# A change to a kernel

A Trainium2 kernel in Tile. Each change is traced through the code before it is run; then its result is given, and at the end why.

## The inputs

From the reference program:

~~~python
D_MODEL = 1024
BATCH = 1
SEQ = 256
DEPTH = 1
ATTN_HEADS = 8
HEAD_DIM = D_MODEL // 16
ATTN_WIDTH = ATTN_HEADS * HEAD_DIM
ROPE_DIM = HEAD_DIM // 4
ROPE_THETA = 500000.0
MOBA_BLOCK = 256
MOBA_TOP_K = 3
QUERY_CHUNK = 64
POOL_WINDOWS = (2, 4, 8, 16)
POOL_GROUPS = len(POOL_WINDOWS)
POOL_WIDTH = D_MODEL // 2
POOL_GROUP_DIM = POOL_WIDTH // POOL_GROUPS
N_BRANCHES = 2
IN_WIDTH = 3 * ATTN_WIDTH + POOL_WIDTH + N_BRANCHES * D_MODEL
D_FF = 2816
CONV_WIDTH = 3
EPS = 1e-6
NEG_INF = -1e30
kernel_name = "hybrid_moba_pool_convffn"
_drawn_inputs = setup_inputs
def setup_inputs(seed: int = 0) -> dict:
    key = jax.random.key(seed)
    ks = jax.random.split(key, 17)
    L = DEPTH
    f32 = jnp.float32
    def nrm(k, shape, scale):
        return jax.random.normal(k, shape, f32) * scale
    return {
        "x": nrm(ks[0], (BATCH, SEQ, D_MODEL), 1.0),
        "norm_mix_g": 1.0 + nrm(ks[1], (L, D_MODEL), 0.02),
        "w_in": nrm(ks[2], (L, D_MODEL, IN_WIDTH), D_MODEL ** -0.5),
        "b_gate": nrm(ks[3], (L, N_BRANCHES * D_MODEL), 0.1),
        "q_norm_g": 1.0 + nrm(ks[4], (L, HEAD_DIM), 0.02),
        "k_norm_g": 1.0 + nrm(ks[5], (L, HEAD_DIM), 0.02),
        "w_pool": nrm(ks[6], (L, POOL_GROUPS, POOL_GROUP_DIM, POOL_GROUP_DIM), POOL_GROUP_DIM ** -0.5),
        "pool_scale": 1.0 + nrm(ks[7], (L, POOL_WIDTH), 0.1),
        "w_branch_attn": nrm(ks[8], (L, ATTN_WIDTH, D_MODEL), ATTN_WIDTH ** -0.5),
        "w_branch_pool": nrm(ks[9], (L, POOL_WIDTH, D_MODEL), POOL_WIDTH ** -0.5),
        "w_out": nrm(ks[10], (L, D_MODEL, D_MODEL), D_MODEL ** -0.5),
        "norm_ffn_g": 1.0 + nrm(ks[11], (L, D_MODEL), 0.02),
        "w_up": nrm(ks[12], (L, D_MODEL, 2 * D_FF), D_MODEL ** -0.5),
        "conv_w": nrm(ks[13], (L, CONV_WIDTH, 2 * D_FF), CONV_WIDTH ** -0.5),
        "conv_b": nrm(ks[14], (L, 2 * D_FF), 0.02),
        "w_down": nrm(ks[15], (L, D_FF, D_MODEL), D_FF ** -0.5),
    }
def setup_inputs(seed=0):
    import zlib
    import numpy as np
    out = dict(_drawn_inputs(seed))
    spreads = {}
    factors = {'norm_mix_g': 4.839,
     'b_gate': 3.091,
     'q_norm_g': 8.0,
     'k_norm_g': 8.0,
     'norm_ffn_g': 4.003,
     'conv_b': 4.211}
    for name, (base, spread) in spreads.items():
        noise = np.random.default_rng([zlib.crc32(name.encode()), seed]).standard_normal(out[name].shape)
        drawn = base * np.exp(spread * noise) if base else spread * noise
        out[name] = __import__('jax').numpy.asarray(drawn.astype(out[name].dtype))
    for name, factor in factors.items():
        out[name] = (out[name] * factor).astype(out[name].dtype)
    return out
~~~

## The kernel

This version passes the check below. Lines that stand in the diff are not repeated here, as marked.

~~~python
from contextlib import ExitStack
import concourse.bass as bass
import concourse.tile as tile
from concourse import mybir
from concourse.masks import make_identity
from concourse._compat import with_exitstack
F32 = mybir.dt.float32
F32R = mybir.dt.float32r
AF = mybir.ActivationFunctionType
ALU = mybir.AluOpType
AX = mybir.AxisListType
P = 128
S = 256
NT = S // P
D = 1024
KD = D // P
H = 8
DH = 64
AW = H * DH
KA = AW // P
PW = 512
NG = 4
WINDOWS = (2, 4, 8, 16)
FF = 2816
KF = FF // P
ROPE = 16
HALF = ROPE // 2
EPS = 1e-6
NEG = -1e30
CH = 2048
C_FFN = 0
C_BG = C_FFN + KD
C_PS = C_BG + 2 * KD
C_CW = C_PS + NG
C_CB = C_CW + 3 * 2 * KF
C_QG = C_CB + 2 * KF
C_KG = C_QG + DH
C_COS = C_KG + DH
# ... lines 39 to 44 stand in the diff
    nc = tc.nc
    const = ctx.enter_context(tc.tile_pool(name="const", bufs=1))
    raw_p = ctx.enter_context(tc.tile_pool(name="raw", bufs=4))
    whi_p = ctx.enter_context(tc.tile_pool(name="whi", bufs=4))
    wlo_p = ctx.enter_context(tc.tile_pool(name="wlo", bufs=4))
# ... lines 50 to 93 stand in the diff
    nc.gpsimd.memset(mask, 0.0)
    nc.gpsimd.affine_select(out=mask[:, 1:3, :], in_=mask[:, 1:3, :], compare_op=ALU.is_ge, fill=NEG,
                            base=0, pattern=[[0, 2], [-1, P]], channel_multiplier=1)
# ... lines 97 to 155 stand in the diff
        q2 = tmp.tile([P, H, DH], F32, tag="q2", bufs=1, name=f"q2_{name}{t}")
        nc.scalar.activation(q2, p3, AF.Square, scale=r)
        nc.vector.scalar_tensor_tensor(qg, p3, r, g, ALU.mult, ALU.mult)
        ss = tmp.tile([P, H], F32, tag="ss", name=f"ss_{name}{t}")
        nc.vector.tensor_reduce(ss, q2, axis=AX.X, op=ALU.add)
# ... lines 161 to 177 stand in the diff
        flat = qg.rearrange("p h d -> p (h d)")
# ... lines 179 to 196 stand in the diff
        for k in range(KD):
            sl = slice(k * 256 + c * P, k * 256 + (c + 1) * P)
            mm3(ps[:, 0:S], (hi[:, sl], lo[:, sl]), (xhi[:, k, :], xlo[:, k, :]), k == 0, k == KD - 1)
        return ps
    poolh = act.tile([P, NG, S], F32R, tag="poolh", name="poolh")
    pooll = act.tile([P, NG, S], F32R, tag="pooll", name="pooll")
    PAD = 16
    def pool_group(g, ps):
        w = WINDOWS[g]
        u = tmp.tile([P, PAD + S], F32, tag="pu", name=f"pu{g}")
        nc.gpsimd.memset(u[:, 0:PAD], 0.0)
        nc.vector.tensor_tensor(u[:, PAD:], ps[:, 0:S], R1, ALU.mult)
        cur, step = u, 1
        while step < w:
            nxt = tmp.tile([P, PAD + S], F32, tag=f"pw{step % 3}", bufs=2, name=f"pw{g}_{step}")
# ... lines 212 to 240 stand in the diff
            rows = slice(j * DH, (j + 1) * DH)
            nc.tensor.matmul(ps[:, j, 0:S], qT[rows, hp, P:S], kT[rows, hp, :], start=True, stop=True)
            nc.tensor.matmul(ps[:, j, S:S + P], qT[rows, hp, 0:P], kT[rows, hp, 0:P], start=True, stop=True)
        sm = tmp.tile([P, 2, 3 * P], F32, tag="sm", name=f"sm{hp}")
        nc.vector.tensor_tensor(sm, ps[:, :, 0:3 * P],
                                mask.rearrange("p a b -> p (a b)")[:, None, :].to_broadcast([P, 2, 3 * P]), ALU.add)
        mx = tmp.tile([P, 2, 2], F32, tag="mx", name=f"mx{hp}")
        nc.vector.tensor_reduce(mx[:, 1, :], sm[:, :, 0:S], axis=AX.X, op=ALU.max)
        nc.vector.tensor_reduce(mx[:, 0, :], sm[:, :, S:3 * P], axis=AX.X, op=ALU.max)
        nc.vector.tensor_scalar(mx, mx, -(DH ** -0.5), None, op0=ALU.mult)
# ... lines 251 to 269 stand in the diff
            h = 2 * hp + j
            cs = slice(h * DH, (h + 1) * DH)
            nc.tensor.matmul(pov[:, 0, j, :], pT[:, j, S:3 * P], vn[:, 0, cs], start=True, stop=True)
            nc.tensor.matmul(pov[:, 1, j, :], pT[:, j, 0:P], vn[:, 0, cs], start=True, stop=False)
# ... lines 274 to 309 stand in the diff
        for k in range(4):
# ... lines 311 to 406 stand in the diff
def _layout(np, x, norm_mix_g, w_in, b_gate, q_norm_g, k_norm_g, w_pool, pool_scale, w_branch_attn,
            w_branch_pool, w_out, norm_ffn_g, w_up, conv_w, conv_b, w_down):
    def cols(v):
        return v.reshape(-1, P).T
    def every(v):
        return np.broadcast_to(v.reshape(1, -1), (P, v.size))
    w_in = w_in[0]
    wqkv = _tiles(np, w_in[:, :3 * AW], 512).reshape(3, P, 2, CH).transpose(0, 2, 1, 3).reshape(6, P, CH)
    wpg = _tiles(np, w_in[:, 3 * AW:], 256).reshape(-1, P, CH)
    up = w_up[0].reshape(D, 2, KF, P).transpose(0, 2, 1, 3).reshape(D, 2 * FF)
    f = np.float32
    inv = np.power(f(500000.0), -(np.arange(HALF, dtype=f) / f(HALF))).astype(f)
    ang = np.arange(S, dtype=f)[:, None] * inv[None, :]
    cos, sin = np.cos(ang).astype(f), np.sin(ang).astype(f)
    cc = np.concatenate([cos, cos], 1).reshape(NT, P, ROPE).transpose(1, 0, 2).reshape(P, -1)
    ss = np.concatenate([-sin, sin], 1).reshape(NT, P, ROPE).transpose(1, 0, 2).reshape(P, -1)
    par = np.concatenate([cols(norm_ffn_g[0]), cols(b_gate[0]), cols(pool_scale[0]),
                          cols(conv_w[0]), cols(conv_b[0]),
                          every(q_norm_g[0]), every(k_norm_g[0]), cc, ss], axis=1)
    return {
        "xT": x[0].T.reshape(KD, P, S).transpose(1, 0, 2),
        "gmix": cols(norm_mix_g[0]),
        "par": par,
        "wqkv": wqkv,
        "wpg": wpg,
        "wpool": w_pool[0].transpose(1, 0, 2).reshape(P, NG * P),
        "wba": _tiles(np, w_branch_attn[0], 512).reshape(2, P, CH),
        "wbp": _tiles(np, w_branch_pool[0], 512).reshape(2, P, CH),
        "wout": _tiles(np, w_out[0], 256).reshape(4, P, CH),
        "wup": _tiles(np, up, 256).reshape(KF, P, CH),
        "wdn": w_down[0].reshape(KF // 2, 2, P, D).transpose(0, 2, 1, 3).reshape(KF // 2, P, CH),
    }
def kernel(**inputs):
    import numpy as np
    import concourse.bacc as bacc
    from concourse.bass_utils import run_bass_kernel_spmd
    nc = bacc.Bacc("TRN2", target_bir_lowering=False, num_devices=1)
    arrays, args = {}, []
    for name, a in _layout(np, **{k: np.asarray(v) for k, v in inputs.items()}).items():
        a = np.ascontiguousarray(a)
        arrays[f"in_{name}"] = a
        args.append(nc.dram_tensor(f"in_{name}", a.shape, mybir.dt.from_np(a.dtype), kind="ExternalInput").ap())
    args.append(nc.dram_tensor("out_T", (P, KD, S), F32, kind="ExternalOutput").ap())
    with tile.TileContext(nc) as tc:
        hybrid_layer_kernel(tc, *args)
    r = run_bass_kernel_spmd(nc, [arrays], core_ids=[0])
    got = r.results[0]["out_T"]
    return np.ascontiguousarray(got.transpose(2, 1, 0).reshape(1, S, D))
~~~

## The check

Each version is built for the chip and then run in the instruction-level simulator with its race detector on. The run must end, and the outputs must be finite and agree with the reference within bounds. A version can fail by a data race, a semaphore race, a deadlock, NaN or inf, wrong values, a read of memory that it has not written, or a refusal by the build. The simulator fills memory that was never written with NaN and refuses most reads of bytes that still belong to an earlier tile. Tile gives a tile its slot at its first write; tiles of one tag take their slots in the order in which the code first writes them, while other ready work may be reordered; a deadlock over slots is found when the kernel is built.

## Change 1, to the kernel above

~~~diff
--- before.py
+++ after.py
@@ -39,6 +39,7 @@
 C_SIN = C_COS + NT * ROPE
 C_END = C_SIN + NT * ROPE
 LAG = 3
+WARM = 12
 @with_exitstack
 def hybrid_layer_kernel(ctx: ExitStack, tc: tile.TileContext, xT_d, gmix_d, par_d, wqkv_d, wpg_d,
                         wpool_d, wba_d, wbp_d, wout_d, wup_d, wdn_d, out_d):
@@ -50,44 +51,100 @@
     act = ctx.enter_context(tc.tile_pool(name="act", bufs=1))
     mm = ctx.enter_context(tc.tile_pool(name="mm", bufs=4, space=bass.MemoryType.PSUM))
     ps2 = ctx.enter_context(tc.tile_pool(name="ps2", bufs=2, space=bass.MemoryType.PSUM))
+    mixer = ExitStack()
+    tmp = mixer.enter_context(tc.tile_pool(name="tmp", bufs=2))
     def bank(name):
         return mm.tile([P, 512], F32, tag="mm", name=name)
-    def split(hi, lo, src, scale=None):
+    def high(hi, src, scale=1.0):
+        nc.scalar.activation(hi, src, AF.Copy, scale=scale)
+    def low(lo, hi, src, scale=None):
         if scale is None:
-            nc.scalar.activation(hi, src, AF.Copy)
             nc.vector.tensor_tensor(lo, src, hi.bitcast(F32), ALU.subtract)
         else:
-            nc.scalar.activation(hi, src, AF.Copy, scale=scale)
             nc.vector.scalar_tensor_tensor(lo, src, scale, hi.bitcast(F32), ALU.mult, ALU.subtract)
-    def weights(src, name, parts=1, shape=None, n=CH):
-        raw = raw_p.tile([P, CH], F32, tag="raw", name=f"raw_{name}")
-        hi = whi_p.tile([P, CH], F32R, tag="whi", name=f"hi_{name}")
-        lo = wlo_p.tile([P, CH], F32R, tag="wlo", name=f"lo_{name}")
-        step = n // parts
-        for i in range(parts):
-            sl = slice(i * step, (i + 1) * step)
-            nc.sync.dma_start(out=raw[:, sl], in_=src[:, sl])
-        for i in range(parts):
-            sl = slice(i * step, (i + 1) * step)
-            split(hi[:, sl], lo[:, sl], raw[:, sl])
-        return hi, lo
     def mm3(out, st, mv, start, stop, **kw):
         (sh, sl), (mh, ml) = st, mv
         nc.tensor.matmul(out, sh, mh, start=start, stop=False, **kw)
         nc.tensor.matmul(out, sh, ml, start=False, stop=False, **kw)
         nc.tensor.matmul(out, sl, mh, start=False, stop=stop, **kw)
-    mixer = ExitStack()
-    tmp = mixer.enter_context(tc.tile_pool(name="tmp", bufs=2))
+    order = [("q", wqkv_d[c]) for c in range(2)] + [("k", wqkv_d[2 + c]) for c in range(2)]
+    order += [("v", wqkv_d[4 + c]) for c in range(2)] + [("p", wpg_d[c]) for c in range(2)]
+    order += [("g", wpg_d[2 + c]) for c in range(KD)] + [("pool", wpool_d)]
+    order += [("bp", wbp_d[c]) for c in range(2)] + [("ba", wba_d[c]) for c in range(2)]
+    order += [("o", wout_d[c]) for c in range(4)]
+    for i in range(KF):
+        order.append(("up", wup_d[i]))
+        if i >= LAG and (i - LAG) % 2 == 0:
+            order.append(("dn", wdn_d[(i - LAG) // 2]))
+    order += [("dn", wdn_d[c]) for c in range((KF - LAG + 1) // 2, KF // 2)]
+    raws, his, los = {}, {}, {}
+    loaded = [0]
+    def load(parts=1, between=None):
+        c = loaded[0]
+        if c == len(order):
+            return
+        loaded[0] += 1
+        name, src = order[c]
+        n = src.shape[-1]
+        raws[c] = raw_p.tile([P, CH], F32, tag="raw", name=f"raw_{name}{c}")
+        cuts = [i * n // parts for i in range(parts + 1)] if isinstance(parts, int) else parts
+        for i in range(len(cuts) - 1):
+            if between:
+                between(i)
+            nc.sync.dma_start(out=raws[c][:, cuts[i]:cuts[i + 1]], in_=src[:, cuts[i]:cuts[i + 1]])
+    pieces = []
+    for c, (name, src) in enumerate(order):
+        n, parts = src.shape[-1], 4 if name == "q" else 2 if src.shape[-1] == CH else 1
+        pieces += [(c, slice(i * n // parts, (i + 1) * n // parts), i == 0, i == parts - 1) for i in range(parts)]
+    at = [0, 0]
+    def next_high():
+        if at[0] < len(pieces):
+            c, sl, first, _ = pieces[at[0]]
+            at[0] += 1
+            if first:
+                his[c] = whi_p.tile([P, CH], F32R, tag="whi", name=f"hi_{order[c][0]}{c}")
+                los[c] = wlo_p.tile([P, CH], F32R, tag="wlo", name=f"lo_{order[c][0]}{c}")
+            high(his[c][:, sl], raws[c][:, sl])
+    def next_low():
+        if at[1] < at[0]:
+            c, sl, _, last = pieces[at[1]]
+            at[1] += 1
+            low(los[c][:, sl], his[c][:, sl], raws[c][:, sl])
+            if last:
+                load()
+    def ahead():
+        next_high()
+        next_low()
+    used = [0]
+    def chunk(name):
+        c = used[0]
+        used[0] += 1
+        assert order[c][0] == name and all(p[0] > c for p in pieces[at[1]:]), (name, order[c][0])
+        return his[c], los[c]
+    ones = const.tile([P, P], F32, name="ones")
+    nc.vector.memset(ones, 1.0)
     gmix = const.tile([P, KD], F32, name="gmix")
     nc.scalar.dma_start(out=gmix, in_=gmix_d)
     xT = act.tile([P, KD, S], F32, name="xT")
     xhi = act.tile([P, KD, S], F32R, tag="xhi", name="xhi")
     xlo = act.tile([P, KD, S], F32R, tag="xlo", name="xlo")
     par = const.tile([P, C_END], F32, name="par")
+    scrap = const.tile([P, 1], F32, name="scrap")
+    nc.scalar.activation(scrap, ones[:, 0:1], AF.Copy)
+    XC = ([0, 512, 1024, 2048], [0, 1024, 2048])
+    for c in range(2):
+        def with_x(i):
+            sl = slice(4 * c + XC[c][i] // 512, 4 * c + XC[c][i + 1] // 512)
+            nc.sync.dma_start(out=xT[:, sl, :], in_=xT_d[:, sl, :])
+        load(XC[c], with_x)
+    nc.scalar.dma_start(out=par, in_=par_d)
+    load(2)
+    load()
+    warm = bank("ps_warm")
+    for i in range(WARM):
+        nc.tensor.matmul(warm[:, 0:P], ones, ones, start=True, stop=True)
     ident = const.tile([P, P], F32, name="ident")
     make_identity(nc, ident)
-    ones = const.tile([P, P], F32, name="ones")
-    nc.gpsimd.memset(ones, 1.0)
     mhalf = const.tile([P, H], F32, name="mhalf")
     nc.gpsimd.memset(mhalf, -0.5)
     mask = const.tile([P, 3, P], F32, name="mask")
@@ -97,59 +154,50 @@
     rcnt = const.tile([P, 16], F32, name="rcnt")
     nc.gpsimd.iota(rcnt, pattern=[[1, 16]], base=1, channel_multiplier=0,
                    allow_small_or_imprecise_dtypes=True)
+    ssum = tmp.tile([P, S], F32, tag="ssum", bufs=1, name="ssum")
+    for k in range(KD):
+        high(xhi[:, k, :], xT[:, k, :], gmix[:, k:k + 1])
+        low(xlo[:, k, :], xhi[:, k, :], xT[:, k, :], gmix[:, k:k + 1])
+        ahead()
+        if k == 0:
+            nc.gpsimd.tensor_tensor(ssum, xT[:, 0, :], xT[:, 0, :], ALU.mult)
+        else:
+            s1 = tmp.tile([P, S], F32, tag="pl", name=f"s1_{k}")
+            nc.gpsimd.tensor_tensor(s1, xT[:, k, :], xT[:, k, :], ALU.mult)
+            nc.gpsimd.tensor_tensor(ssum, ssum, s1, ALU.add)
     nc.vector.reciprocal(rcnt, rcnt)
-    raws = []
-    for c in range(2):
-        raw = raw_p.tile([P, CH], F32, tag="raw", name=f"raw_q{c}")
-        raws.append(raw)
-        for h in range(2):
-            k = 4 * c + 2 * h
-            nc.sync.dma_start(out=xT[:, k:k + 2, :], in_=xT_d[:, k:k + 2, :])
-            nc.sync.dma_start(out=raw[:, h * 1024:(h + 1) * 1024], in_=wqkv_d[c, :, h * 1024:(h + 1) * 1024])
-    nc.scalar.dma_start(out=par, in_=par_d)
-    wq = []
-    for c in range(2):
-        hi = whi_p.tile([P, CH], F32R, tag="whi", name=f"hi_q{c}")
-        lo = wlo_p.tile([P, CH], F32R, tag="wlo", name=f"lo_q{c}")
-        for h in range(4):
-            k = 4 * c + h
-            split(xhi[:, k, :], xlo[:, k, :], xT[:, k, :], gmix[:, k:k + 1])
-            sl = slice(h * 512, (h + 1) * 512)
-            split(hi[:, sl], lo[:, sl], raws[c][:, sl])
-        wq.append((hi, lo))
-    sq = act.tile([P, 2 * KD, S], F32, tag="gates", name="sq")
-    nc.scalar.activation(sq[:, 0:KD], xT, AF.Square)
-    for n in (4, 2, 1):
-        nc.gpsimd.tensor_tensor(sq[:, 0:n], sq[:, 0:n], sq[:, n:2 * n], ALU.add)
     R1 = const.tile([P, S], F32, name="R1")
-    rtok = const.tile([P, NT], F32, name="rtok")
-    def statistics(ss, rtok, R, name):
-        pr = bank(f"ps_{name}")
+    rtok1 = const.tile([P, NT], F32, name="rtok1")
+    R2 = const.tile([P, S], F32, name="R2")
+    rtok2 = const.tile([P, NT], F32, name="rtok2")
+    diag = const.tile([P, NT, P], F32, name="diag")
+    def token_rms(pr, ss, rtok, name):
         for t in range(NT):
             nc.tensor.matmul(pr[:, t:t + 1], ss[:, t * P:(t + 1) * P], ones[:, 0:1], start=True, stop=True)
         v = const.tile([P, NT], F32, name=f"var_{name}")
         nc.vector.tensor_scalar(v, pr[:, 0:NT], 1.0 / D, EPS, op0=ALU.mult, op1=ALU.add)
         nc.gpsimd.tensor_tensor(rtok, v, mhalf[:, 0:NT], ALU.pow)
-        diag = const.tile([P, NT, P], F32, name=f"diag_{name}")
         for t in range(NT):
             nc.vector.tensor_scalar(diag[:, t, :], ident, rtok[:, t:t + 1], None, op0=ALU.mult)
-        pb = bank(f"ps_{name}b")
-        nc.tensor.matmul(pb[:, 0:S], ones, diag.rearrange("p t c -> p (t c)"), start=True, stop=True)
-        nc.vector.tensor_copy(R, pb[:, 0:S])
+    def spread_rms(pb, R):
+        nc.tensor.matmul(pb, ones, diag.rearrange("p t c -> p (t c)"), start=True, stop=True)
+        nc.vector.tensor_copy(R, pb)
     qkT = act.tile([P, 2, KA, S], F32, tag="qk", name="qkT")
     qT, kT = qkT[:, 0], qkT[:, 1]
     vn = act.tile([P, 2 * NT, AW], F32, tag="v", name="vn")
-    def project(w, name):
+    def project(name, hook):
         pt = [bank(f"ps_{name}{t}") for t in range(NT)]
         for k in range(KD):
-            hi, lo = w[k // 4]
+            if k % 4 == 0:
+                hi, lo = chunk(name)
             sl = slice((k % 4) * 512, (k % 4 + 1) * 512)
             for t in range(NT):
                 ts = slice(t * P, (t + 1) * P)
                 mm3(pt[t], (xhi[:, k, ts], xlo[:, k, ts]), (hi[:, sl], lo[:, sl]), k == 0, k == KD - 1)
+            hook(k)
         return pt
-    def norm_rope(pt, t, gcol, dst, name):
-        r = rtok[:, t:t + 1]
+    def norm_evacuate(pt, t, gcol, name):
+        r = rtok1[:, t:t + 1]
         g = par[:, None, gcol:gcol + DH].to_broadcast([P, H, DH])
         p3 = pt.rearrange("p (h d) -> p h d", d=DH)
         qg = tmp.tile([P, H, DH], F32, tag="qg", name=f"qg_{name}{t}")
@@ -161,17 +209,17 @@
         nc.vector.tensor_scalar(ss, ss, 1.0 / DH, EPS, op0=ALU.mult, op1=ALU.add)
         rh = tmp.tile([P, H], F32, tag="rh", name=f"rh_{name}{t}")
         nc.gpsimd.tensor_tensor(rh, ss, mhalf[:, 0:H], ALU.pow)
-        nc.vector.tensor_tensor(qg, qg, rh[:, :, None].to_broadcast([P, H, DH]), ALU.mult)
+        nc.gpsimd.tensor_tensor(qg, qg, rh[:, :, None].to_broadcast([P, H, DH]), ALU.mult)
         cos = par[:, None, C_COS + t * ROPE:C_COS + (t + 1) * ROPE].to_broadcast([P, H, ROPE])
         sin = par[:, None, C_SIN + t * ROPE:C_SIN + (t + 1) * ROPE]
         ta = tmp.tile([P, H, ROPE], F32, tag="ropea", name=f"ra_{name}{t}")
         tb = tmp.tile([P, H, ROPE], F32, tag="ropeb", name=f"rb_{name}{t}")
-        nc.vector.tensor_tensor(ta, qg[:, :, 0:ROPE], cos, ALU.mult)
-        nc.vector.tensor_tensor(tb[:, :, 0:HALF], qg[:, :, HALF:ROPE],
+        nc.gpsimd.tensor_tensor(ta, qg[:, :, 0:ROPE], cos, ALU.mult)
+        nc.gpsimd.tensor_tensor(tb[:, :, 0:HALF], qg[:, :, HALF:ROPE],
                                 sin[:, :, 0:HALF].to_broadcast([P, H, HALF]), ALU.mult)
-        nc.vector.tensor_tensor(tb[:, :, HALF:ROPE], qg[:, :, 0:HALF],
+        nc.gpsimd.tensor_tensor(tb[:, :, HALF:ROPE], qg[:, :, 0:HALF],
                                 sin[:, :, HALF:ROPE].to_broadcast([P, H, HALF]), ALU.mult)
-        nc.vector.tensor_tensor(qg[:, :, 0:ROPE], ta, tb, ALU.add)
+        nc.gpsimd.tensor_tensor(qg[:, :, 0:ROPE], ta, tb, ALU.add)
         return qg
     def to_heads(qg, t, dst, name):
         pq = bank(f"ps_t{name}{t}")
@@ -179,18 +227,47 @@
         for j in range(KA):
             nc.tensor.transpose(pq[:, j * P:(j + 1) * P], flat[:, j * P:(j + 1) * P], ident)
         nc.scalar.activation(dst[:, :, t * P:(t + 1) * P], pq.rearrange("p (j c) -> p j c", c=P), AF.Copy)
-    ptq = project(wq, "q")
-    statistics(sq[:, 0], rtok, R1, "n1")
-    wk = [weights(wqkv_d[2 + c], f"k{c}", parts=2) for c in range(2)]
-    qg = [norm_rope(ptq[t], t, C_QG, qT, "q") for t in range(NT)]
-    ptk = project(wk, "k")
-    wv = [weights(wqkv_d[4 + c], f"v{c}") for c in range(2)]
+    def on_q(k):
+        if k in (1, 3):
+            next_high()
+            if k == 3:
+                next_low()
+        elif k % 2 == 1:
+            ahead()
+    def on_k(k):
+        if k == 0:
+            pr = bank("ps_n1")
+            token_rms(pr, ssum, rtok1, "n1")
+            for t in range(NT):
+                qg.append(norm_evacuate(ptq[t], t, C_QG, "q"))
+        if k % 2 == 1:
+            ahead()
+        if k == 5:
+            spread_rms(bank("ps_n1b")[:, 0:S], R1)
+    def on_v(k):
+        if k % 2 == 1:
+            ahead()
+        if k == 1:
+            for t in range(NT):
+                kg.append(norm_evacuate(ptk[t], t, C_KG, "k"))
+    qg, kg = [], []
+    ptq = project("q", on_q)
+    ptk = project("k", on_k)
+    for t in range(NT):
+        pass
+    ptv = project("v", on_v)
+    for t in range(NT):
+        nc.scalar.activation(vn[:, t, :], ptv[t], AF.Copy, scale=rtok1[:, t:t + 1])
     for t in range(NT):
         to_heads(qg[t], t, qT, "q")
-    kg = [norm_rope(ptk[t], t, C_KG, kT, "k") for t in range(NT)]
-    ptv = project(wv, "v")
-    for t in range(NT):
-        nc.scalar.activation(vn[:, t, :], ptv[t], AF.Copy, scale=rtok[:, t:t + 1])
+    due = {}
+    clock = [0]
+    def later(n, fn, *args):
+        due.setdefault(clock[0] + n, []).append((fn, args))
+    def tick():
+        clock[0] += 1
+        for fn, args in due.pop(clock[0], []):
+            fn(*args)
     def feature_tile(w, c, name):
         hi, lo = w
         ps = bank(f"ps_{name}")
@@ -212,29 +289,29 @@
             nc.gpsimd.tensor_copy(nxt[:, 0:step], cur[:, 0:step])
             nc.gpsimd.tensor_tensor(nxt[:, step:], cur[:, step:], cur[:, 0:PAD + S - step], ALU.add)
             cur, step = nxt, 2 * step
+        later(2, pool_mean, g, u, cur)
+    def pool_mean(g, u, cur):
+        w = WINDOWS[g]
         pl = tmp.tile([P, S], F32, tag="pl", name=f"pl{g}")
         nc.vector.scalar_tensor_tensor(pl, cur[:, PAD:], 1.0 / w, u[:, PAD:], ALU.mult, ALU.subtract)
         fix = tmp.tile([P, 16], F32, tag="fix", name=f"fix{g}")
         nc.vector.tensor_tensor(fix[:, 0:w - 1], cur[:, PAD:PAD + w - 1], rcnt[:, 0:w - 1], ALU.mult)
         nc.vector.tensor_tensor(pl[:, 0:w - 1], fix[:, 0:w - 1], u[:, PAD:PAD + w - 1], ALU.subtract)
-        split(poolh[:, g, :], pooll[:, g, :], pl)
+        high(poolh[:, g, :], pl)
+        later(1, low, pooll[:, g, :], poolh[:, g, :], pl)
     for b in range(2):
-        w = weights(wpg_d[b], f"p{b}")
+        w = chunk("p")
         for c in range(2):
-            pool_group(2 * b + c, feature_tile(w, c, f"u{b}{c}"))
+            ps = feature_tile(w, c, f"u{b}{c}")
+            tick()
+            ahead()
+            pool_group(2 * b + c, ps)
         if b == 0:
             for t in range(NT):
                 to_heads(kg[t], t, kT, "k")
-    gates = act.tile([P, 2 * KD, S], F32, tag="gates", name="gates")
-    def gate_block(b):
-        w = weights(wpg_d[2 + b], f"g{b}")
-        for c in range(2):
-            f = 2 * b + c
-            ps = feature_tile(w, c, f"g{b}{c}")
-            nc.vector.tensor_tensor(gates[:, f, :], ps[:, 0:S], R1, ALU.mult)
     ath = act.tile([P, KA, S], F32R, tag="ath", name="ath")
     atl = act.tile([P, KA, S], F32R, tag="atl", name="atl")
-    last_exp = []
+    gates = act.tile([P, 2 * KD, S], F32, name="gates")
     def scores(hp):
         ps = ps2.tile([P, 2, 512], F32, tag="ps2", name=f"ps_s{hp}")
         for j in range(2):
@@ -251,19 +328,20 @@
         sums = tmp.tile([P, 2, 2], F32, tag="sums", name=f"sums{hp}")
         for j in range(2):
             for t, cols in ((1, slice(0, S)), (0, slice(S, 3 * P))):
-                e = nc.scalar.activation(sm[:, j, cols], sm[:, j, cols], AF.Exp, bias=mx[:, t, j:j + 1],
-                                         scale=DH ** -0.5, accum_out=sums[:, t, j:j + 1])
-        last_exp.append(e)
-        rs = tmp.tile([P, 2, 2], F32, tag="rs", name=f"rs{hp}")
-        nc.vector.reciprocal(rs, sums)
-        return sm, rs
-    def values(hp, sm, rs):
+                nc.scalar.activation(sm[:, j, cols], sm[:, j, cols], AF.Exp, bias=mx[:, t, j:j + 1],
+                                     scale=DH ** -0.5, accum_out=sums[:, t, j:j + 1])
+        later(2, weigh, hp, sm, sums)
+    def weigh(hp, sm, sums):
         pp = ps2.tile([P, 2, 512], F32, tag="ps2", name=f"ps_p{hp}")
         for j in range(2):
             for b in range(3):
                 nc.tensor.transpose(pp[:, j, b * P:(b + 1) * P], sm[:, j, b * P:(b + 1) * P], ident)
+        rs = tmp.tile([P, 2, 2], F32, tag="rs", name=f"rs{hp}")
+        nc.vector.reciprocal(rs, sums)
         pT = tmp.tile([P, 2, 3 * P], F32, tag="pT", name=f"pT{hp}")
         nc.scalar.activation(pT, pp[:, :, 0:3 * P], AF.Copy)
+        later(1, values, hp, pT, rs)
+    def values(hp, pT, rs):
         po = bank(f"ps_o{hp}")
         pov = po[:, 0:2 * P].rearrange("p (t j d) -> p t j d", t=2, j=2)
         for j in range(2):
@@ -274,36 +352,41 @@
             nc.tensor.matmul(pov[:, 1, j, :], pT[:, j, P:S], vn[:, 1, cs], start=False, stop=True)
         an = tmp.tile([P, 2, 2, DH], F32, tag="an", name=f"an{hp}")
         nc.vector.tensor_tensor(an, pov, rs[:, :, :, None].to_broadcast([P, 2, 2, DH]), ALU.mult)
-        return an
+        later(1, heads_out, hp, an)
     def heads_out(hp, an):
         pa = bank(f"ps_a{hp}")
         for t in range(NT):
             nc.tensor.transpose(pa[:, t * P:(t + 1) * P], an[:, t].rearrange("p j d -> p (j d)"), ident)
-        split(ath[:, hp, :], atl[:, hp, :], pa[:, 0:S])
-    sc, an = {}, {}
-    for step in range(KA + 2):
-        if step < KA:
-            sc[step] = scores(step)
-        gate_block(step) if step < KD else None
-        if 1 <= step <= KA:
-            an[step - 1] = values(step - 1, *sc[step - 1])
-        if 2 <= step <= KA + 1:
-            heads_out(step - 2, an[step - 2])
-    for b in range(KA + 2, KD):
-        gate_block(b)
-    with tc.issue_after(last_exp[-1].ins):
-        for f in range(2 * KD):
+        high(ath[:, hp, :], pa[:, 0:S])
+        low(atl[:, hp, :], ath[:, hp, :], pa[:, 0:S])
+    def sigmoids(*fs):
+        for f in fs:
             nc.scalar.activation(gates[:, f, :], gates[:, f, :], AF.Sigmoid, bias=par[:, C_BG + f:C_BG + f + 1])
-    wph, wpl = weights(wpool_d, "wpool", n=NG * P)
+    GORDER = list(range(KD // 2, KD)) + list(range(KD // 2))
+    for n in range(2 * KD):
+        if n % 4 == 0:
+            scores(n // 4)
+        b, c = n // 2, n % 2
+        if c == 0:
+            w = chunk("g")
+        ps = feature_tile(w, c, f"g{n}")
+        tick()
+        ahead()
+        nc.vector.tensor_tensor(gates[:, n, :], ps[:, 0:S], R1, ALU.mult)
+        if n == 2 * KD - 2:
+            sigmoids(*range(KD, n + 1))
+    sigmoids(2 * KD - 1)
+    wph, wpl = chunk("pool")
+    pm = [bank(f"ps_m{i}") for i in range(2)]
     for g in range(NG):
-        ps = bank(f"ps_m{g}")
         sl = slice(g * P, (g + 1) * P)
-        mm3(ps[:, 0:S], (wph[:, sl], wpl[:, sl]), (poolh[:, g, :], pooll[:, g, :]), True, True)
-        split(poolh[:, g, :], pooll[:, g, :], ps[:, 0:S], par[:, C_PS + g:C_PS + g + 1])
-    mixer.close()
-    tmp = ctx.enter_context(tc.tile_pool(name="ffn", bufs=2))
-    mh = act.tile([P, KD, S], F32R, tag="qk", name="mh")
-    ml = act.tile([P, KD, S], F32R, tag="v", name="ml")
+        o = pm[g // 2][:, (g % 2) * S:(g % 2 + 1) * S]
+        mm3(o, (wph[:, sl], wpl[:, sl]), (poolh[:, g, :], pooll[:, g, :]), True, True)
+    for g in range(NG):
+        o = pm[g // 2][:, (g % 2) * S:(g % 2 + 1) * S]
+        high(poolh[:, g, :], o, par[:, C_PS + g:C_PS + g + 1])
+        low(pooll[:, g, :], poolh[:, g, :], o, par[:, C_PS + g:C_PS + g + 1])
+    ahead()
     def branch(src, oph, opl, j, w):
         hi, lo = w
         ps = bank(f"ps_b{src}{j}")
@@ -311,96 +394,161 @@
             sl = slice(k * 512 + (j % 4) * P, k * 512 + (j % 4 + 1) * P)
             mm3(ps[:, 0:S], (hi[:, sl], lo[:, sl]), (oph[:, k, :], opl[:, k, :]), k == 0, k == 3)
         return ps
-    for c in range(2):
-        w = weights(wbp_d[c], f"bp{c}")
-        for j in range(4 * c, 4 * c + 4):
-            ps = branch("p", poolh, pooll, j, w)
-            nc.vector.tensor_tensor(gates[:, KD + j, :], ps[:, 0:S], gates[:, KD + j, :], ALU.mult)
-    for c in range(2):
-        w = weights(wba_d[c], f"ba{c}")
-        for j in range(4 * c, 4 * c + 4):
-            ps = branch("a", ath, atl, j, w)
-            nc.vector.tensor_tensor(gates[:, j, :], ps[:, 0:S], gates[:, j, :], ALU.mult)
-            nc.vector.tensor_tensor(gates[:, j, :], gates[:, j, :], gates[:, KD + j, :], ALU.add)
-            split(mh[:, j, :], ml[:, j, :], gates[:, j, :])
+    for j in range(KD):
+        if j % 4 == 0:
+            w = chunk("bp")
+        ps = branch("p", poolh, pooll, j, w)
+        if j % 2 == 1:
+            tick()
+            ahead()
+        sigmoids(j)
+        nc.vector.tensor_tensor(gates[:, KD + j, :], ps[:, 0:S], gates[:, KD + j, :], ALU.mult)
+    mixer.close()
+    tmp = ctx.enter_context(tc.tile_pool(name="ffn", bufs=2))
+    mh = act.tile([P, KD, S], F32R, tag="qk", name="mh")
+    ml = act.tile([P, KD, S], F32R, tag="v", name="ml")
+    pend = []
+    for j in range(KD):
+        if j % 4 == 0:
+            w = chunk("ba")
+        ps = branch("a", ath, atl, j, w)
+        if j % 2 == 1:
+            ahead()
+        nc.vector.tensor_tensor(gates[:, j, :], ps[:, 0:S], gates[:, j, :], ALU.mult)
+        nc.gpsimd.tensor_tensor(gates[:, j, :], gates[:, j, :], gates[:, KD + j, :], ALU.add)
+        high(mh[:, j, :], gates[:, j, :])
+        if j:
+            low(ml[:, j - 1, :], mh[:, j - 1, :], gates[:, j - 1, :])
+    low(ml[:, KD - 1, :], mh[:, KD - 1, :], gates[:, KD - 1, :])
     hhi = act.tile([P, KD, S], F32R, tag="xhi", name="hhi")
     hlo = act.tile([P, KD, S], F32R, tag="xlo", name="hlo")
     ss2 = tmp.tile([P, S], F32, tag="ss2", bufs=1, name="ss2")
-    def paired(w, opers, name):
+    def tile_part(w, opers, c, ps, ks):
         hi, lo = w
         oph, opl = opers
-        ps = [bank(f"ps_{name}{c}") for c in range(2)]
-        for ks in (range(KD - 1), range(KD - 1, KD)):
+        for k in ks:
+            sl = slice(k * 256 + c * P, k * 256 + (c + 1) * P)
+            mm3(ps[:, 0:S], (hi[:, sl], lo[:, sl]), (oph[:, k, :], opl[:, k, :]), k == 0, k == KD - 1)
+    def residual(j, ps):
+        nc.vector.tensor_tensor(xT[:, j, :], ps[:, 0:S], xT[:, j, :], ALU.add)
+        high(hhi[:, j, :], xT[:, j, :], par[:, C_FFN + j:C_FFN + j + 1])
+        s2 = tmp.tile([P, S], F32, tag="s2", name=f"s2_{j}")
+        nc.scalar.activation(s2, xT[:, j, :], AF.Square)
+        if j == 0:
+            nc.gpsimd.tensor_copy(ss2, s2)
+        else:
+            nc.gpsimd.tensor_tensor(ss2, ss2, s2, ALU.add)
+        low(hlo[:, j, :], hhi[:, j, :], xT[:, j, :], par[:, C_FFN + j:C_FFN + j + 1])
+    for b in range(4):
+        w = chunk("o")
+        ps = [bank(f"ps_out{b}{c}") for c in range(2)]
+        if b == 0:
+            for ks in (range(KD - 1), range(KD - 1, KD)):
+                for c in range(2):
+                    tile_part(w, (mh, ml), c, ps[c], ks)
+            ahead()
+            residual(0, ps[0])
+            ahead()
+            residual(1, ps[1])
+        else:
             for c in range(2):
-                for k in ks:
-                    sl = slice(k * 256 + c * P, k * 256 + (c + 1) * P)
-                    mm3(ps[c][:, 0:S], (hi[:, sl], lo[:, sl]), (oph[:, k, :], opl[:, k, :]),
-                        k == 0, k == KD - 1)
-        return ps
-    for b in range(4):
-        w = weights(wout_d[b], f"o{b}")
-        ps = paired(w, (mh, ml), f"o{b}")
-        for c in range(2):
-            j = 2 * b + c
-            nc.vector.tensor_tensor(xT[:, j, :], ps[c][:, 0:S], xT[:, j, :], ALU.add)
-            split(hhi[:, j, :], hlo[:, j, :], xT[:, j, :], par[:, C_FFN + j:C_FFN + j + 1])
-            s2 = tmp.tile([P, S], F32, tag="s2", name=f"s2_{j}")
-            nc.scalar.activation(s2, xT[:, j, :], AF.Square)
-            if j == 0:
-                nc.gpsimd.tensor_copy(ss2, s2)
-            else:
-                nc.gpsimd.tensor_tensor(ss2, ss2, s2, ALU.add)
-    R2 = const.tile([P, S], F32, name="R2")
-    rtok2 = const.tile([P, NT], F32, name="rtok2")
-    acc = [ps2.tile([P, 2, 512], F32, tag="ps2", name=f"ps_d{i}") for i in range(2)]
+                tile_part(w, (mh, ml), c, ps[c], range(KD))
+                ahead()
+                residual(2 * b + c, ps[c])
     acch, accl = {}, {}
-    def conv(ps, f, name):
+    def taps(u, f, c):
+        cw = [par[:, C_CW + j * 2 * KF + f:C_CW + j * 2 * KF + f + 1] for j in range(3)]
+        nc.vector.scalar_tensor_tensor(c[:, 1:S], u[:, 0:S - 1], cw[1], c[:, 1:S], ALU.mult, ALU.add)
+        nc.vector.scalar_tensor_tensor(c[:, 2:S], u[:, 0:S - 2], cw[0], c[:, 2:S], ALU.mult, ALU.add)
+    def normed(ps, f, name):
         u = tmp.tile([P, S], F32, tag="u", bufs=3, name=f"u_{name}")
         nc.vector.tensor_tensor(u, ps[:, 0:S], R2, ALU.mult)
-        cw = [par[:, C_CW + j * 2 * KF + f:C_CW + j * 2 * KF + f + 1] for j in range(3)]
-        cb = par[:, C_CB + f:C_CB + f + 1]
         c = tmp.tile([P, S], F32, tag="cv", bufs=4, name=f"c_{name}")
-        nc.scalar.activation(c, u, AF.Identity, scale=cw[2], bias=cb)
-        nc.vector.scalar_tensor_tensor(c[:, 1:S], u[:, 0:S - 1], cw[1], c[:, 1:S], ALU.mult, ALU.add)
-        nc.vector.scalar_tensor_tensor(c[:, 2:S], u[:, 0:S - 2], cw[0], c[:, 2:S], ALU.mult, ALU.add)
-        return c
-    def up(i):
-        w = weights(wup_d[i], f"up{i}")
-        ps = paired(w, (hhi, hlo), f"up{i}")
-        if i == 0:
-            statistics(ss2, rtok2, R2, "n2")
-        cg = conv(ps[0], i, f"g{i}")
-        cv = conv(ps[1], KF + i, f"v{i}")
-        nc.scalar.activation(cg, cg, AF.Silu)
-        nc.vector.tensor_tensor(cv, cg, cv, ALU.mult)
-        ah = tmp.tile([P, S], F32R, tag="ah", bufs=LAG + 2, name=f"ah{i}")
-        al = tmp.tile([P, S], F32R, tag="al", bufs=LAG + 2, name=f"al{i}")
-        split(ah, al, cv)
-        acch[i], accl[i] = ah, al
+        cw = par[:, C_CW + 2 * 2 * KF + f:C_CW + 2 * 2 * KF + f + 1]
+        nc.scalar.activation(c, u, AF.Identity, scale=cw, bias=par[:, C_CB + f:C_CB + f + 1])
+        return u, c
+    def gate_part(i, ps):
+        return normed(ps, i, f"g{i}")
+    def gate_done(i, uc):
+        taps(uc[0], i, uc[1])
+        nc.scalar.activation(uc[1], uc[1], AF.Silu)
+    def value_done(i, g, uc):
+        taps(uc[0], KF + i, uc[1])
+        nc.vector.tensor_tensor(uc[1], g[1], uc[1], ALU.mult)
+        acch[i] = tmp.tile([P, S], F32R, tag="ah", bufs=LAG + 2, name=f"ah{i}")
+        accl[i] = tmp.tile([P, S], F32R, tag="al", bufs=LAG + 2, name=f"al{i}")
+        high(acch[i], uc[1])
+        return uc[1]
+    acc = []
     wd = {}
-    def down(i):
-        if i % 2 == 0:
-            wd[i // 2] = weights(wdn_d[i // 2], f"dn{i // 2}")
+    def down(i, ms):
+        if i % 2 == 0 and i // 2 not in wd:
+            wd[i // 2] = chunk("dn")
         hi, lo = wd[i // 2]
-        for m in range(KD):
+        for m in ms:
             sl = slice((i % 2) * D + m * P, (i % 2) * D + (m + 1) * P)
-            (sh, s_l), (a, b) = (hi[:, sl], lo[:, sl]), (acch[i], accl[i])
             o = acc[m // 4][:, (m // 2) % 2, (m % 2) * S:(m % 2 + 1) * S]
             first = i == 0 and m % 2 == 0
-            last = i == KF - 1
-            nc.tensor.matmul(o, sh, a, start=first, stop=False, skip_group_check=True)
-            nc.tensor.matmul(o, sh, b, start=False, stop=False, skip_group_check=True)
-            nc.tensor.matmul(o, s_l, a, start=False, stop=last, skip_group_check=True)
-    for i in range(KF + LAG):
-        if i < KF:
-            up(i)
+            nc.tensor.matmul(o, hi[:, sl], acch[i], start=first, stop=False, skip_group_check=True)
+            nc.tensor.matmul(o, hi[:, sl], accl[i], start=False, stop=False, skip_group_check=True)
+            nc.tensor.matmul(o, lo[:, sl], acch[i], start=False, stop=i == KF - 1, skip_group_check=True)
+    def finish(i, act_i):
+        low(accl[i], acch[i], act_i)
+    w0 = chunk("up")
+    ps0 = [bank(f"ps_up0{c}") for c in range(2)]
+    for ks in (range(KD - 1), range(KD - 1, KD)):
+        for c in range(2):
+            tile_part(w0, (hhi, hlo), c, ps0[c], ks)
+    ahead()
+    ahead()
+    stat = ps2.tile([P, 2, 512], F32, tag="ps2", name="ps_n2")
+    token_rms(stat[:, 0, :], ss2, rtok2, "n2")
+    w1 = chunk("up")
+    ps1 = [bank(f"ps_up1{c}") for c in range(2)]
+    tile_part(w1, (hhi, hlo), 0, ps1[0], range(KD))
+    spread_rms(stat[:, 1, 0:S], R2)
+    ug = gate_part(0, ps0[0])
+    uv = normed(ps0[1], KF, "v0")
+    gate_done(0, ug)
+    done = value_done(0, ug, uv)
+    ahead()
+    for i in range(1, KF):
+        if i > 1:
+            w1 = chunk("up")
+            ps1 = [bank(f"ps_up{i}{c}") for c in range(2)]
+            tile_part(w1, (hhi, hlo), 0, ps1[0], range(KD))
+            ahead()
+        finish(i - 1, done)
+        ug = gate_part(i, ps1[0])
+        tile_part(w1, (hhi, hlo), 1, ps1[1], range(KD))
+        ahead()
+        gate_done(i, ug)
+        uv = normed(ps1[1], KF + i, f"v{i}")
         if i >= LAG:
-            down(i - LAG)
+            if i == LAG:
+                acc += [ps2.tile([P, 2, 512], F32, tag="ps2", name=f"ps_d{n}") for n in range(2)]
+            down(i - LAG, range(KD))
+            ahead()
+        done = value_done(i, ug, uv)
+    finish(KF - 1, done)
+    for i in range(KF - LAG, KF - 2):
+        down(i, range(KD))
+        ahead()
+        ahead()
     for b in range(4):
+        for i in (KF - 2, KF - 1):
+            down(i, (2 * b, 2 * b + 1))
         o = tmp.tile([P, 2, S], F32, tag="o", bufs=2, name=f"o{b}")
         nc.vector.tensor_tensor(o, acc[b // 2][:, b % 2, :].rearrange("p (a s) -> p a s", a=2),
                                 xT[:, 2 * b:2 * b + 2, :], ALU.add)
         nc.sync.dma_start(out=out_d[:, 2 * b:2 * b + 2, :], in_=o)
+    last = {}
+    for i in nc.cur_bb.bb.instructions:
+        if i.engine in last:
+            tc.add_manual_dep(i, last[i.engine].name,
+                              mybir.DependencyInfo(mybir.DependencyClass.NoSync, mybir.DependencyReason.DATA),
+                              reason="program order")
+        last[i.engine] = i
 def _tiles(np, w, cols):
     k, n = w.shape
     return w.reshape(k // P, P, n // cols, cols).transpose(2, 1, 0, 3)
~~~

### Trace

1. Hunks in diff order.
   - `WARM = 12` is added.
   - `split` becomes `high` (ScalarE) and `low` (VectorE). `weights` becomes `order`, `load`, `pieces`, `next_high`, `next_low` and `chunk`, over tags raw, whi and wlo (4 slots each). `mixer`/`tmp` open earlier.
   - `ones` moves to a VectorE memset. `scrap` is new, and `warm` takes a bank of tag mm.
   - The square sum moves to `ssum` on GpSimd. `statistics` is divided into `token_rms` and `spread_rms`.
   - `project` takes a hook. `norm_evacuate` puts the rope on GpSimd. `on_q`, `on_k` and `on_v` pace the weights; `on_k` and `on_v` also place the statistics and norms.
   - `later`/`tick` defer pool means, `weigh`, `values` and `heads_out`. `gates` loses its shared tag.
   - `pm` packs two pool groups in a bank. The branch, output and FFN loops are re-paced. `stat` and `acc` use ps2.
   - Manual NoSync edges follow program order.

2. Does the weight pacing ever fail its assertion? Chunks: 8 for q,k,v,p, 8 g, 1 pool, 4 branch, 4 o, 33 up/dn, total 58. Pieces: 4+4 for q, then 2 each, 1 for pool, total 119. After the eight `ahead()` calls `at` is (8, 8). `on_q` gives highs 9, 10, 11, 12 and lows 9, 10, 11. The first k chunk needs 10 lows and has 11. The k hooks at 1, 3, 5 and 7 give (16, 15); v chunk c4 needs 14. After v, (20, 19); p needs 18. At gate n=15, (40, 39). The o loop ends at (57, 56); up0 needs 55. At i=3 there are 62 lows and 61 are needed; each two trips add six pieces and three chunks. At i=21 there are 116 and 115 are needed; the last dn needs 119 and has 119. The assertion holds.

3. Can a whi first write wait on a later reader? Chunk c4 is first written at `on_k` k=1, and c0's matmuls end in the q projection. At n=12 pool chunk c16 takes c12's slot while c14 is in use. At i=5, when c33 is first written, the readers of c29 (dn0), `down(0)` and `down(1)`, precede it. At i=21, when c57 is first written, the readers of c53 (dn8), `down(16)` and `down(17)`, precede it. This rotation closes. Raw chunk c+4 is loaded only after the last `low` of c, so it closes too.

4. Are new operands legal? GpSimd now does `qg * rh`, the rope and `ssum`; `qg`, `rh`, `ta`, `tb`, `par`, `xT` and `s1` are SBUF tiles, which matters because the Trainium skill's PSUM page states that GpSimd cannot touch PSUM. The PSUM reads `p3` and `pr` stay on VectorE and ScalarE. `ones` is set before `warm` and `scrap` read it.

5. PSUM tag mm: `bufs=4`, each tile [P, 512] F32 = 2048 bytes = one bank. First writes in code order:
   - `ps_warm`: the warm matmuls, no other accessor, free once they end.
   - `ps_q0`, `ps_q1`: at k=0 of `project("q", on_q)`.
   - `ps_k0`, `ps_k1`: at k=0 of `project("k", on_k)`.
   - `ps_n1`: in `on_k(0)`, by `pr = bank("ps_n1")` and `token_rms(pr, ssum, rtok1, "n1")`.

   The loop body runs `mm3(pt[t], ...)` for both t and only then `hook(k)`, so both k tiles come before `ps_n1`. Slots: warm 0, q0 1, q1 2, k0 3, k1 0.

6. Which slot can `ps_n1` receive? Is q0 or q1 free by then? Their only readers are in `norm_evacuate`: `nc.scalar.activation(q2, p3, AF.Square, scale=r)` and `scalar_tensor_tensor(qg, p3, r, g, ...)`, with `r = rtok1[:, t:t + 1]`. `on_q` has no read of `ptq`. The `norm_evacuate(ptq[t], ...)` calls stand in `on_k(0)` after `token_rms`.

7. Who writes `rtok1`? Only `nc.gpsimd.tensor_tensor(rtok, v, mhalf[:, 0:NT], ALU.pow)` in `token_rms`, with `v` from `pr[:, 0:NT]`. So q0 and q1 are released after `rtok1`, `rtok1` follows `v`, `v` follows the matmuls into `ps_n1`, and those need a slot.

8. Could k0 or k1 supply the slot instead? They accumulate until k=7, with `k == KD - 1` as stop, and are read by `norm_evacuate(ptk[t], ...)` in `on_v(1)`, which also needs `rtok1`. Neither can be free. Four live tiles occupy four slots, and a fifth is needed to free any of them.

9. Could reordering save it by placing the statistics matmuls before the k matmuls? Tiles of one tag are first written in code order, and the k tiles come before `ps_n1`. The warm bank's slot has therefore gone to k1. Even without `ps_warm`, q0, q1, k0 and k1 would fill four slots. The cycle holds on every schedule: `ps_n1` slot → release of `ps_q0` → `rtok1` → `ps_n1` contents. In the former order `statistics` ran before `ptk = project(...)`, with only q0 and q1 live.

10. Remaining places. The FFN statistics take `stat` from ps2, separate from the mm banks: `stat` is outside them, so that place has no such cycle. `acc` takes two ps2 slots at i=3, after `stat` was read. The deferred chain ends in time: scores at n=12, `weigh` on the second tick after, `values` one tick later (n=14), `heads_out` at n=15, before `mixer.close()`. The two groups in one `pm` bank use disjoint columns, each with its own start; their last matmul precedes the next start, so no partial sum is lost.

11. Weighing: the weight rotation, operands and deferred work close. The mm tag does not: five tiles must be live at `on_k(0)` in four slots, independent of timing. Slot allocation happens during the build, before any value or race could be observed. The forecast is a deadlock over PSUM slots found when the kernel is built.

Verdict before the run: it deadlocks (chance of passing: 3 in 100).

### Result

The version deadlocked.

~~~text
DeadlockException: Deadlock detected!
Tile ps_n1_276 (needed by I-277, InstMatmult from kernel.py::176) is waiting for a slot of tag 'mm' of pool 'mm' (bufs=4); all of that tag's slots are held by ps_k0_268, ps_k1_269, ps_q0_205, ps_q1_206.
Tile raw_p7_326 (needed by I-327, InstDMACopy from kernel.py::94) is waiting for a slot of tag 'raw' of pool 'raw' (bufs=4); all of that tag's slots are held by raw_k3_105, raw_p6_252, raw_v4_160, raw_v5_192.
If the tiles on a line above must be live at the same time, raise bufs= for their tag or give some of them another tag.
  line 598, in kernel: with tile.TileContext(nc) as tc:
~~~

## Trying a fix

Steps 5 to 9 found it: ps_n1_276, needed by I-277, wants one of four 'mm' slots held by ps_q0_205, ps_q1_206, ps_k0_268, ps_k1_269. A ps2 tile supplies it. The same slip awaits tag qg: kg is written before to_heads reads qg; idle tag pT serves.

~~~diff
--- before.py
+++ after.py
@@ -201,5 +201,5 @@
         g = par[:, None, gcol:gcol + DH].to_broadcast([P, H, DH])
         p3 = pt.rearrange("p (h d) -> p h d", d=DH)
-        qg = tmp.tile([P, H, DH], F32, tag="qg", name=f"qg_{name}{t}")
+        qg = tmp.tile([P, H, DH], F32, tag="qg" if name == "q" else "pT", name=f"qg_{name}{t}")
         q2 = tmp.tile([P, H, DH], F32, tag="q2", bufs=1, name=f"q2_{name}{t}")
         nc.scalar.activation(q2, p3, AF.Square, scale=r)
@@ -237,6 +237,6 @@
     def on_k(k):
         if k == 0:
-            pr = bank("ps_n1")
-            token_rms(pr, ssum, rtok1, "n1")
+            pr = ps2.tile([P, 2, 512], F32, tag="ps2", name="ps_n1")
+            token_rms(pr[:, 0, :], ssum, rtok1, "n1")
             for t in range(NT):
                 qg.append(norm_evacuate(ptq[t], t, C_QG, "q"))
~~~

`token_rms` no longer needs an mm bank, so rtok1 can release q0 and q1 for ps_n1b and v. The k norms no longer wait for transposes that need their banks. Both ps2 slots are idle until scores, and pT holds two 3072-byte slots, idle until weigh, after both kg tiles are transposed. No space is added. The risk left is another ordering cycle under the program-order edges, or a numerical fault not reached before. Chance of passing: 84 in 100.

The patched version passed the check.

The run confirms that the two edits together build and pass; it does not show that the `qg` edit was needed, since no run tested either alone. The patched version was not run on a chip. The patch cures the fault for the check and keeps every deferral. It gives up one of the two idle `ps2` slots during the statistics and lets the first two `pT` tiles wait for the k transposes, which `scores` needs anyway. No other place needs mending.

## Why change 1 failed

The rule that decides the case comes from the stated slot order and the message: a tile may wait for a slot only if some holder can be released without that tile's contents. Before the change, `statistics` ran before `ptk = project(...)`, with only the two q banks live.

The `raw_p7` line is likely a consequence: `raw_k3` is released by a `low` in `on_k(1)`, which the program-order edges put behind the VectorE work of `token_rms`.

A second cycle, which no run showed, likely stood behind the first. With tag `qg` at two slots, the write of the first k norm tile waits for the q transposes. These need an `mm` bank while k0, k1, v0 and v1 hold all four. The `vn` copies that free v0 stand on ScalarE behind the second k write of `q2` (`bufs=1`), which waits for VectorE work behind that same k norm tile. The rule is the same, across three tags and two engine orders. Before the change, `to_heads(qg[t], ...)` stood ahead of the k norms.

On a chip. The build stops while the instructions are being ordered, so no program exists and nothing reaches a chip.

The trace in hindsight. Steps 5 to 9 decided it and hold, first-write order and `rtok1` chain included. Recounted: 58 chunks, 119 pieces, (16, 15) after the k hooks, (40, 39) after the gates, and 62 against 61 at i=3. The failing run settles that `ps_n1` gets no slot and does not reach the later places; the patched version built and passed, which bears out the rest of the weight rotation and the deferred chain. Step 10 left tag `qg` unexamined, where `kg` is written in `on_v(1)` before `to_heads(qg[t], ...)`, so the likely second cycle was missed. The `raw_p7` stall was not forecast. No deciding step rested on left-out lines.

To carry over. When evacuation of PSUM banks is deferred behind a value computed through a bank of the same tag, count the tiles already first written at that point against `bufs`, and trace what each holder needs before it is released. With program-order edges added, do the same for each SBUF tag whose next tile is now written before the old one's last reader.
